# A change to a kernel

A Trainium2 kernel in Tile. Each change is traced through the code before it is run; then its result is given, and at the end why.

## The inputs

From the reference program:

~~~python
D_MODEL = 1024
BATCH = 1
SEQ = 1024
DEPTH = 2
CONV_WIDTH_MIX = D_MODEL // 2
CONV_GROUPS = 8
CONV_K = 3
DIFF_HEADS = 4
DIFF_HEAD_DIM = 64
DIFF_WIDTH = DIFF_HEADS * 2 * DIFF_HEAD_DIM
IN_WIDTH = 3 * CONV_WIDTH_MIX + 3 * DIFF_WIDTH
SPLITS = [CONV_WIDTH_MIX, 2 * CONV_WIDTH_MIX, 3 * CONV_WIDTH_MIX,
          3 * CONV_WIDTH_MIX + DIFF_WIDTH, 3 * CONV_WIDTH_MIX + 2 * DIFF_WIDTH]
Q_BLOCK = 128
ROPE_THETA = 10000.0
SUBLN_EPS = 1e-5
RWKV_HEAD = 64
RWKV_HEADS = D_MODEL // RWKV_HEAD
LORA_DECAY = 64
LORA_AAA = 64
LORA_MV = 32
LORA_GATE = 160
GN_EPS = 64e-5
D_FF = 2816
FFN_CONV_K = 3
DN_ALPHA = (2 * DEPTH) ** 0.25
DN_BETA = (8 * DEPTH) ** -0.25
LN_EPS = 1e-5
N_EVEN = (DEPTH + 1) // 2
N_ODD = DEPTH // 2
kernel_name = 'hybrid_shortconv_diffattn_rwkv7_deepnorm'
~~~

The reference program's inputs, by name, type and shape:

~~~text
x: float32 [1, 1024, 1024]
ev_w_in: float32 [1, 1024, 3072]
ev_conv_w: float32 [1, 3, 512]
ev_lam_q1: float32 [1, 64]
ev_lam_k1: float32 [1, 64]
ev_lam_q2: float32 [1, 64]
ev_lam_k2: float32 [1, 64]
ev_subln_g: float32 [1, 128]
ev_w_out: float32 [1, 1024, 1024]
rw_mix: float32 [1, 6, 1024]
rw_w_r: float32 [1, 1024, 1024]
rw_w_k: float32 [1, 1024, 1024]
rw_w_v: float32 [1, 1024, 1024]
rw_w_o: float32 [1, 1024, 1024]
rw_w0: float32 [1, 1024]
rw_w1: float32 [1, 1024, 64]
rw_w2: float32 [1, 64, 1024]
rw_a0: float32 [1, 1024]
rw_a1: float32 [1, 1024, 64]
rw_a2: float32 [1, 64, 1024]
rw_g1: float32 [1, 1024, 160]
rw_g2: float32 [1, 160, 1024]
rw_k_k: float32 [1, 1024]
rw_k_a: float32 [1, 1024]
rw_r_k: float32 [1, 16, 64]
rw_gn_g: float32 [1, 1024]
rw_gn_b: float32 [1, 1024]
rw_v0: float32 [0, 1024]
rw_v1: float32 [0, 1024, 32]
rw_v2: float32 [0, 32, 1024]
ffn_w_up: float32 [2, 1024, 5632]
ffn_conv_w: float32 [2, 3, 5632]
ffn_conv_b: float32 [2, 5632]
ffn_w_down: float32 [2, 2816, 1024]
ln1_g: float32 [2, 1024]
ln1_b: float32 [2, 1024]
ln2_g: float32 [2, 1024]
ln2_b: float32 [2, 1024]
~~~

## The kernel

This version passes the check below. Parts that the changes do not touch are left out, as marked.

~~~python
import math
from contextlib import ExitStack
import numpy as np
import concourse.bass as bass
import concourse.tile as tile
from concourse import mybir
from concourse._compat import with_exitstack
F32 = mybir.dt.float32
F32R = mybir.dt.float32r
AF = mybir.ActivationFunctionType
ALU = mybir.AluOpType
AX = mybir.AxisListType
P = 128
T = 1024
D = 1024
KT = D // P
FF = 2816
NC = FF // P
ALPHA = 4.0 ** 0.25
LN_EPS = 1e-5
GN_EPS = 64e-5
SUB_EPS = 1e-5
LAM_INIT = 0.8 - 0.6 * math.exp(-0.0)
DECAY_C = math.exp(-0.5)
NEG = -1.0e30
SOLVE_AHEAD = 300
# ... lines 27 to 36 left out
NPAR = _n
class Kern:
    def __init__(self, ctx, tc, ins, out):
# ... lines 40 to 43 left out
        self.pu = ctx.enter_context(tc.tile_pool(name="pu", bufs=40))
        self.pw = ctx.enter_context(tc.tile_pool(name="pw", bufs=6))
        self.pr = ctx.enter_context(tc.tile_pool(name="pr", bufs=2))
        self.ph = ctx.enter_context(tc.tile_pool(name="ph", bufs=2))
        self.ps = ctx.enter_context(tc.tile_pool(name="ps", bufs=4))
        self.pc = ctx.enter_context(tc.tile_pool(name="pc", bufs=1))
        self.pA = ctx.enter_context(tc.tile_pool(name="pA", bufs=2, space=bass.MemoryType.PSUM))
        self.pB = ctx.enter_context(tc.tile_pool(name="pB", bufs=4, space=bass.MemoryType.PSUM))
        self.pd = ctx.enter_context(tc.tile_pool(name="pd", bufs=1, space=bass.MemoryType.DRAM))
        self.par = self.pc.tile([P, NPAR], F32, name="par")
        nc.sync.dma_start(self.par, ins["par"])
        self.ident = self.pc.tile([P, P], F32, name="ident")
        nc.sync.dma_start(self.ident, ins["ident"])
        self.mhalf = self.pc.tile([P, 16], F32, name="mhalf")
        nc.vector.memset(self.mhalf, -0.5)
    def nm(self, s):
        self.uid += 1
        return f"{s}_{self.uid}"
    def U(self, s="u", dt=F32, shape=(P, 1024)):
        return self.pu.tile(list(shape), dt, tag="u", name=self.nm(s))
    def W(self, s="w", dt=F32R):
        return self.pw.tile([P, 1024], dt, tag="w", name=self.nm(s))
    def RAW(self, s="raw"):
        return self.pr.tile([P, 1024], F32, tag="raw", name=self.nm(s))
    def H(self, s="h"):
        return self.ph.tile([P, 512], F32, tag="h", name=self.nm(s))
    def S(self, w, s="s", tag=None, bufs=None):
        kw = {"bufs": bufs} if bufs else {}
        return self.ps.tile([P, w], F32, tag=tag or f"s{w}", name=self.nm(s), **kw)
    def A(self, s="psA"):
        return self.pA.tile([P, 1024], F32, tag="A", name=self.nm(s))
    def B(self, s="psB"):
        return self.pB.tile([P, 512], F32, tag="B", name=self.nm(s))
    def pc_(self, name, i=0):
        o, w = _cols[name]
        return self.par[:, o + i:o + i + 1]
    def split(self, raw, hi, lo):
        self.nc.scalar.copy(hi, raw)
        self.nc.vector.tensor_sub(lo, raw, hi.bitcast(F32))
    def load_split(self, src, alloc, s="w"):
        raw = self.RAW()
        self.nc.sync.dma_start(raw, src)
        hi, lo = alloc(s + "h", F32R), alloc(s + "l", F32R)
        self.split(raw, hi, lo)
        return hi, lo
    def mm3(self, ps, ah, al, bh, bl, first, last):
        nc = self.nc
        nc.tensor.matmul(ps, ah, bh, start=first, stop=False)
        nc.tensor.matmul(ps, ah, bl, start=False, stop=False)
        nc.tensor.matmul(ps, al, bh, start=False, stop=last)
    def split_half(self, src, s="x"):
        t = self.U(s, F32R)
        self.nc.scalar.copy(t[:, :512], src)
        self.nc.vector.tensor_sub(t[:, 512:], src, t[:, :512].bitcast(F32))
        return t
    def col_tile(self, ps, wh, wl, xs, h):
        for kt in range(KT):
            ks = slice(kt * P, kt * P + P)
            x = xs[h][kt]
            self.mm3(ps, wh[:, ks], wl[:, ks], x[:, :512], x[:, 512:], kt == 0, kt == KT - 1)
    def ln_stats(self, r):
        nc = self.nc
        st = self.S(12, "bst")
        for j in range(2):
            nc.vector.bn_stats(st[:, j * 6:j * 6 + 6], r[:, j * 512:j * 512 + 512])
        mv = self.S(2, "mv")
        nc.vector.bn_aggr(mv, st)
        rs = self.S(1, "rstd")
        nc.gpsimd.tensor_scalar(rs, mv[:, 1:2], 1.0, LN_EPS, ALU.mult, ALU.add)
        nc.gpsimd.tensor_tensor(rs, rs, self.mhalf[:, 0:1], op=ALU.pow)
        return mv, rs
    def ln_norm(self, r):
        mv, rs = self.ln_stats(r)
        self.nc.vector.tensor_scalar(r, r, mv[:, 0:1], rs, ALU.subtract, ALU.mult)
        return r
    def bc_row(self, src_row, scale=None):
        t = self.U("bc")
        self.nc.sync.dma_start(t, src_row.broadcast_to([P, D]))
        if scale is not None:
            self.nc.gpsimd.tensor_scalar(t, t, scale, 0.0, ALU.mult, ALU.add)
        return t
    def ln_affine(self, dst, z, gbc, bbc, eng):
        eng.tensor_tensor(dst, z, gbc, op=ALU.mult)
        eng.tensor_tensor(dst, dst, bbc, op=ALU.add)
    def to_channels(self, zs, half, gname, bname, xs=None, xf=None):
        nc = self.nc
        hs = slice(half * 512, half * 512 + 512)
        for kt in range(KT):
# ... lines 132 to 136 left out
            if xs is not None:
# ... lines 138 to 140 left out
                xs[half].append(x)
    def ffn(self, l, xs, acc, tail):
        nc = self.nc
        wup, wdn = self.ins["wup"], self.ins["wdn"]
# ... lines 145 to 223 left out
    def mixer0(self):
        nc, ins = self.nc, self.ins
        xs = [[], []]
        for kt in range(KT):
# ... lines 228 to 233 left out
        mneg = self.pc.tile([P, P], F32, tag="sq", name="mneg")
        ones = self.pc.tile([P, 1], F32, name="ones")
# ... lines 236 to 239 left out
        subg = self.pc.tile([P, 1], F32, name="subg")
# ... lines 241 to 244 left out
        lam = self.pc.tile([P, 4], F32, name="lam")
# ... lines 246 to 256 left out
        def proj_half(w, h):
            ps = self.B("pj")
            self.col_tile(ps, w[0], w[1], xs, h)
            return ps
# ... lines 261 to 319 left out
        def softmax_tile(hd, i, ats, sub):
            L = (i + 1) * P
# ... lines 322 to 386 left out
        def seq(*gens):
            for g in gens:
                yield from g
        def run_all(g):
            for _ in g:
                pass
        run_all(seq(qk_unit(0, 0), qk_unit(0, 1), v_unit(0)))
        for hd in range(4):
# ... lines 395 to 401 left out
    def token_operand(self, fs):
        ys = [[self.split_half(f[:, h * 512:h * 512 + 512], "y") for f in fs] for h in range(2)]
        def get(kt, t):
            y, o = ys[t // 4][kt], (t % 4) * P
            return y[:, o:o + P], y[:, 512 + o:512 + o + P]
        return get
    def rwkv(self, xf):
        nc, ins = self.nc, self.ins
        pc, pd = self.pc, self.pd
        par = self.par
        mixo = _cols["mix"][0]
        der = pc.tile([P, 80], F32, name="der")
# ... lines 414 to 420 left out
        ind = pc.tile([P, 2], F32, name="ind")
        nc.sync.dma_start(ind, ins["ind"])
        blk = pc.tile([P, P], F32, tag="sq", name="blk")
        nc.sync.dma_start(blk, ins["blk"])
        msk = pc.tile([P, P], F32, name="msk")
        nc.sync.dma_start(msk, ins["msk"])
        gc = pc.tile([64, 8, 2, 16], F32, name="gc")
        gateS = [pd.tile([4, P, T], F32, name=f"gateS{i}") for i in range(2)]
        vTS = [pd.tile([P, T], F32, name=f"vTS{i}") for i in range(8)]
        bvS = [pd.tile([4, P, T], F32, name=f"bvS{i}") for i in range(2)]
        vS = pd.tile([8, P, D], F32, name="vS")
        kS = [[pd.tile([4, P, 2, 512], F32, name=f"kS{q}_{i}") for i in range(2)] for q in range(4)]
        def variant(i, kt):
            xm = self.U("xm")
            nc.scalar.activation(xm, xf[kt], AF.Identity, scale=onem(i * 8 + kt))
            nc.vector.scalar_tensor_tensor(xm[:, 1:], xf[kt][:, :T - 1], self.pc_("mix", i * 8 + kt), xm[:, 1:], ALU.mult, ALU.add)
            return xm
# ... lines 438 to 454 left out
        nc.scalar.activation(gf, ga, AF.Tanh, scale=0.5)
# ... lines 456 to 459 left out
        nc.scalar.activation(gf2, gb, AF.Tanh, scale=0.5)
# ... lines 461 to 472 left out
        for ct in range(8):
# ... lines 474 to 495 left out
        def project(i, w, evac):
            xs = [[], []]
            for kt in range(KT):
                xm = variant(i, kt)
                for h in range(2):
                    xs[h].append(self.split_half(xm[:, h * 512:h * 512 + 512], "xv"))
            for ct in range(8):
                wh, wl = self.load_split(w[ct], self.W, "wp")
                ps = self.A("pr")
                for h in range(2):
                    self.col_tile(ps[:, h * 512:h * 512 + 512], wh, wl, xs, h)
                evac(ct, ps)
        def v_evac(ct, ps):
            f = self.U("vT")
            nc.scalar.copy(f, ps)
            nc.sync.dma_start(vTS[ct], f)
            o = self.U("vtok")
            for h in range(2):
                pt = self.B("vt")
                for j in range(4):
                    nc.tensor.transpose(pt[:, j * P:j * P + P], f[:, (h * 4 + j) * P:(h * 4 + j + 1) * P], self.ident)
                nc.scalar.copy(o[:, h * 512:h * 512 + 512], pt)
            nc.sync.dma_start(vS[:, :, ct * P:ct * P + P].rearrange("t p c -> p t c"), o.rearrange("p (t c) -> p t c", c=P))
        project(3, ins["wv"], v_evac)
        rT = []
        def r_evac(ct, ps):
            f = self.U("rT")
            nc.scalar.copy(f, ps)
            rT.append(f)
        project(0, ins["wr"], r_evac)
        def lora2_w(j, lo_first):
            raw = self.RAW()
            nc.sync.dma_start(raw, ins["lo2"][j])
            st, tmp = self.U("l2s", F32R), self.U("l2t", F32R)
            hi, lo = (slice(64, 128), slice(0, 64)) if lo_first else (slice(0, 64), slice(64, 128))
            nc.scalar.copy(tmp, raw)
            nc.scalar.copy(st[hi, :], raw[hi, :])
            nc.vector.tensor_sub(st[lo, :], raw[lo, :], tmp[lo, :].bitcast(F32))
            return st
# ... lines 535 to 537 left out
        nc.sync.dma_start(cmask, ins["cmask"].broadcast_to([P, T]))
        ch = lambda ap: ap.rearrange("p (c s) -> p c s", s=64)
        ch2 = lambda ap: ap.rearrange("p (c a s) -> p c a s", a=2, s=64)
        qac = lambda ap: ap.rearrange("p (q a c s) -> p q a c s", q=2, a=2, s=64)
        qc = lambda ap: ap.rearrange("p (q c s) -> p q c s", q=2, s=64)
        def lora2(st, rows, hi, cs):
            ps = self.A("l2")
            for h in range(2):
                hs = slice(h * 512, h * 512 + 512)
                nc.tensor.matmul(ps[:, hs], st[:, cs], hi[:, hs], start=True, stop=False)
                nc.tensor.matmul(ps[:, hs], st[rows, cs], hid[rows, hs], start=False, stop=True)
            return ps
        def k_evac(ct, psk):
# ... lines 551 to 563 left out
            nc.gpsimd.tensor_scalar(e1, e1, 0.5, 0.5, ALU.mult, ALU.add)
            nc.vector.tensor_tensor_scan(e2, cmask, e1, 0.0, ALU.mult, ALU.add)
            nc.scalar.activation(e1, e2, AF.Exp, scale=-DECAY_C)
            nc.scalar.activation(e2, e2, AF.Exp, scale=DECAY_C)
            for hd in range(2):
                nc.scalar.copy(gc[:, ct, hd, :], ch(e1)[hd * 64:hd * 64 + 64, :, 63])
            pss = self.B("ss")
            for t in range(8):
                nc.tensor.matmul(pss[:, 2 * t:2 * t + 2], sq[:, t * P:t * P + P], ind, start=True, stop=True)
            rs = self.S(16, "krs")
            nc.vector.tensor_scalar(rs, pss[:, :16], 1e-24, None, ALU.max)
# ... lines 575 to 594 left out
            for h in range(2):
                hs = slice(h * 512, h * 512 + 512)
                bv_ = ch2(bk[h])
                nc.vector.scalar_tensor_tensor(bv_[:, :, 0, :], ch(ta[:, hs]), 0.5, ch(e2[:, hs]), ALU.mult, ALU.mult)
                nc.vector.tensor_mul(bv_[:, :, 1, :], ch(kp[:, hs]), ch(e2[:, hs]))
            for h in range(2):
                for qq in range(2):
                    q = 2 * h + qq
                    for o, src in ((0, ar[h]), (1, bk[h])):
                        nc.sync.dma_start(kS[q][ct // 4][ct % 4, :, o], src[:, qq * 512:qq * 512 + 512])
            nc.vector.scalar_tensor_tensor(kp, kp, self.pc_("rk", ct), rT[ct], ALU.mult, ALU.mult)
# ... lines 606 to 614 left out
        ST = self.U("ST")
        nc.vector.memset(ST[0:64, :], 0.0)
        YS = [[pd.tile([P, 1024], F32, name=f"YS{q}_{i}") for i in range(2)] for q in range(4)]
        mbc = [msk[:, j * 64:j * 64 + 64].rearrange("p (o t) -> p o t", o=1).broadcast_to([P, 8, 64]) for j in range(2)]
        def load1(q, g):
            K4 = []
            for j in range(4):
                k4 = self.W("k4", F32)
                nc.sync.dma_start(k4, kS[q][g][j].rearrange("p k c -> p (k c)"))
                K4.append(k4)
            return K4
        def prepare1(q, g, u):
            K4, XS, AR = u["K4"], [], []
            tD = pd.tile([2, 32, 32, 32], F32, name=self.nm("tD"))
            for k in range(2):
                xs, ar = self.U("xs"), self.U("ar")
                for pi in range(2):
                    k4 = K4[2 * k + pi]
                    ps = self.A("am")
                    for hd in range(2):
                        rows = slice(hd * 64, hd * 64 + 64)
                        for c in range(4):
                            o = (hd * 4 + c) * P
                            nc.tensor.matmul(ps[:, o:o + P].rearrange("p (a t) -> p a t", a=2), k4[rows, 512 + c * P:640 + c * P], k4[rows, :512].rearrange("p (a c t) -> p a c t", a=2, t=64)[:, :, c, :], start=True, stop=True)
                    pv = ps.rearrange("p (h a t) -> p h a t", a=2, t=64)
                    for j, dst in ((0, xs), (1, ar)):
                        nc.vector.tensor_mul(dst[:, pi * 512:pi * 512 + 512].rearrange("p (h t) -> p h t", t=64), pv[:, :, j, :], mbc[j])
                    if pi == 0:
                        yield
                xv = xs.rearrange("p (h t) -> p h t", t=64)
                for b in range(2):
                    bs = slice(b * 32, b * 32 + 32)
                    nc.sync.dma_start(tD[b, k * 16:k * 16 + 16].rearrange("h s t -> s h t"), xv[bs, :, bs])
                XS.append(xs)
                AR.append(ar)
                yield
            u["XS"], u["AR"] = XS, AR
            BKT = []
            for k in range(2):
                bt = self.U("bkt")
                pt = self.A("bt")
                for pi in range(2):
                    for c in range(4):
                        o = pi * 512 + c * P
                        nc.tensor.transpose(pt[:, o:o + P], K4[2 * k + pi][:, 512 + c * P:640 + c * P], self.ident)
                nc.scalar.copy(bt, pt)
                BKT.append(bt)
                if k == 0:
                    G = self.U("G")
                    tDf = tD.rearrange("b h s t -> (b h) (s t)")
                    nc.sync.dma_start(G[0:64, :], tDf)
                    nc.sync.dma_start(G[64:128, :], tDf)
                    yield
            u["BKT"] = BKT
            R = self.U("R")
            Gv = G.rearrange("p (s t) -> p s t", t=32)
            Rv = R[:, :512].rearrange("p (j t) -> p j t", t=32)
            for pa in range(2):
                hp = slice(pa * 64, pa * 64 + 64)
                nc.vector.tensor_copy(Rv[hp], G[hp, :].rearrange("p (j a t) -> p j a t", a=2, t=32)[:, :, pa, :])
            for s in range(1, 31):
                nj, nt = (s + 1) // 2, 31 - s
                tv = R[:, 512:512 + nj * nt].rearrange("p (j t) -> p j t", t=nt)
                with self.tc.high_priority(SOLVE_AHEAD):
                    nc.vector.tensor_tensor(tv, Rv[:, :nj, s:s + 1].broadcast_to([P, nj, nt]),
                                            Gv[:, s:s + 1, s + 1:].broadcast_to([P, nj, nt]), op=ALU.mult)
                    nc.vector.tensor_add(Rv[:, :nj, s + 1:], Rv[:, :nj, s + 1:], tv)
                if s % 8 == 0:
                    yield
            for pa in range(2):
                nc.vector.memset(R[pa * 64:pa * 64 + 64, :512][:, pa::34], 1.0)
            nc.vector.tensor_copy(G[:, :512].rearrange("p (t j) -> p t j", j=16), Rv.rearrange("p j t -> p t j"))
            tT = pd.tile([2, 32, 16, 2, 32], F32, name=self.nm("tT"))
            tU = pd.tile([32, 32, 32], F32, name=self.nm("tU"))
            for pa in range(2):
                nc.sync.dma_start(tT[:, :, :, pa, :].rearrange("b h j t -> (b h) j t"), Rv[pa * 64:pa * 64 + 64])
                nc.sync.dma_start(tU[:, :, pa * 16:pa * 16 + 16], G[pa * 64:pa * 64 + 32, :512].rearrange("p (t j) -> p t j", j=16))
            u["tT"], u["tU"] = tT, tU
            yield
        def prepare2(q, g, u):
            XS, tT, tU = u["XS"], u["tT"], u["tU"]
            TT = self.U("TT")
            tv = TT.rearrange("p (h t) -> p h t", t=64)
            for k in range(2):
                nc.gpsimd.memset(tv[64 * k + 32:64 * k + 64, :, 0:32], 0.0)
                for b in range(2):
                    nc.sync.dma_start(tv[64 * k + 32 * b:64 * k + 32 * b + 32, :, b * 32:b * 32 + 32],
                                      tT[b, k * 16:k * 16 + 16].rearrange("h j a t -> (j a) h t"))
                nc.sync.dma_start(XS[k].rearrange("p (h t) -> p h t", t=64)[0:32, :, 0:32],
                                  tU[k * 16:k * 16 + 16].rearrange("h t j -> t h j"))
            u["TT"] = TT
            yield
            for k in range(2):
                pt = self.A("mg")
                r2 = slice(64 * k + 32, 64 * k + 64)
                for hh in range(16):
                    a = XS[k][:, hh * 64:hh * 64 + 64]
                    nc.tensor.matmul(pt[r2, hh * 32:hh * 32 + 32], a[0:32, 32:64], a[0:32, 0:32], start=True, stop=True)
                pm = self.H("pm")
                nc.vector.tensor_copy(pm[r2, :].rearrange("p (h j a) -> p h j a", a=2, j=16), pt[r2, :512].rearrange("p (h a j) -> p h j a", a=2, j=16))
                for hh in range(16):
                    nc.tensor.matmul(pt[0:32, 512 + hh * 32:544 + hh * 32], pm[r2, hh * 32:hh * 32 + 32], TT[r2, hh * 64 + 32:hh * 64 + 64], start=True, stop=True)
                nc.scalar.copy(tv[64 * k:64 * k + 32, :, 32:64], pt[0:32, 512:].rearrange("p (h t) -> p h t", t=32))
                yield
            for k in range(2):
                xv = XS[k].rearrange("p (i h t) -> p i h t", i=2, h=2)
                for hd in range(2):
                    nc.sync.dma_start(xv[0:64, :, hd], kS[q][g][2 * k:2 * k + 2, hd * 64:hd * 64 + 64, 0, 0:256].rearrange("i p t -> p i t"))
            SV, UV = [], []
            for k in range(2):
                sv, uv = self.U("sv"), self.U("uv")
                for t in (sv, uv):
                    nc.sync.dma_start(t[64:128, :].rearrange("p (a v) -> p a v", a=2),
                                      vS[2 * q + k, :, g * 512:g * 512 + 512].rearrange("(a s) v -> s a v", a=2))
                SV.append(sv)
                UV.append(uv)
            u["SV"], u["UV"] = SV, UV
            RB = []
            for hd in range(2):
                rb = self.U("rb")
                nc.sync.dma_start(rb[0:64, :].rearrange("p (i t) -> p i t", i=4),
                                  kS[q][g][:, hd * 64:hd * 64 + 64, 0, 256:512].rearrange("i p t -> p i t"))
                RB.append(rb)
            u["RB"] = RB
            yield
        def recur(q, g, u, pump, late):
            XS, AR, TT, BKT, RB, SV, UV = (u[n] for n in ("XS", "AR", "TT", "BKT", "RB", "SV", "UV"))
            O = self.U("O")
            nc.scalar.copy(SV[0][0:64, 0:512], ST[0:64, g * 512:g * 512 + 512])
            po = [None]
            def heads(sg, c):
                return [(i, hd, (i * 8 + hd * 4 + c) * 64, (c % 2) * 512 + sg * 256 + (i * 2 + hd) * 64) for i in range(2) for hd in range(2)]
            def output(c, sg):
                k, cc = c // 2, c % 2
                if cc == 0 and sg == 0:
                    po[0] = self.B("po")
                for n, (i, hd, o, vo) in enumerate(heads(sg, c)):
                    out = po[0][cc * 64:cc * 64 + 64, sg * 256 + n * 64:sg * 256 + n * 64 + 64]
                    ro = (2 * sg + i) * 256 + c * 64
                    nc.tensor.matmul(out, AR[sg][:, o:o + 64], UV[k][:, vo:vo + 64], start=True, stop=False)
                    nc.tensor.matmul(out, RB[hd][0:64, ro:ro + 64], SV[k][0:64, vo:vo + 64], start=False, stop=True)
                if cc == 1 and sg == 1:
                    nc.scalar.copy(O[:, k * 512:k * 512 + 512], po[0])
            for c in range(4):
                k, cc = c // 2, c % 2
                pss, xss = [], []
                for sg in range(2):
                    ps = self.B("sq")
                    rr = slice(sg * 64, sg * 64 + 64)
                    for n, (i, hd, o, vo) in enumerate(heads(sg, c)):
                        nc.tensor.matmul(ps[rr, n * 64:n * 64 + 64], XS[sg][:, o:o + 64], SV[k][:, vo:vo + 64], start=True, stop=True)
                    xs = self.S(256, "xs")
                    nc.scalar.copy(xs[rr, :], ps[rr, 0:256])
                    pss.append(ps)
                    xss.append(xs)
                late[0]()
                pump(3 * c)
                for sg in range(2):
                    rr = slice(sg * 64, sg * 64 + 64)
                    cols = slice(cc * 512 + sg * 256, cc * 512 + sg * 256 + 256)
                    for n, (i, hd, o, vo) in enumerate(heads(sg, c)):
                        nc.tensor.matmul(pss[sg][0:64, 256 + n * 64:320 + n * 64], TT[rr, o:o + 64], xss[sg][rr, n * 64:n * 64 + 64], start=True, stop=True)
                    nc.scalar.copy(UV[k][0:64, cols], pss[sg][0:64, 256:512])
                late[1]()
                pump(3 * c + 1)
                for sg in range(2):
                    cols = slice(cc * 512 + sg * 256, cc * 512 + sg * 256 + 256)
                    for n, (i, hd, o, vo) in enumerate(heads(sg, c)):
                        ob = i * 512 + c * P + hd * 64
                        nc.tensor.matmul(pss[sg][0:64, n * 64:n * 64 + 64], BKT[sg][:, ob:ob + 64], UV[k][:, vo:vo + 64], start=True, stop=True)
                    sm = self.S(256, "sm")
                    nc.vector.tensor_add(sm[0:64, :], pss[sg][0:64, 0:256], SV[k][0:64, cols])
                    if c < 3:
                        k2, c2 = (c + 1) // 2, (c + 1) % 2
                        dst = SV[k2][0:64, c2 * 512 + sg * 256:c2 * 512 + sg * 256 + 256]
                    else:
                        dst = ST[0:64, g * 512 + sg * 256:g * 512 + sg * 256 + 256]
                    gcv = gc[:, 4 * g + 2 * sg:4 * g + 2 * sg + 2, :, 4 * q + c:4 * q + c + 1].rearrange("p a h o -> p (a h) o").broadcast_to([64, 4, 64])
                    nc.vector.tensor_tensor(dst.rearrange("p (h v) -> p h v", v=64), sm[0:64, :].rearrange("p (h v) -> p h v", v=64), gcv, op=ALU.mult)
                late = [lambda c=c: output(c, 0), lambda c=c: output(c, 1)]
                pump(3 * c + 2)
            return O, late
        def finish(q, g, O):
# ... lines 798 to 807 left out
            Y = self.U("Y")
# ... lines 809 to 811 left out
            nc.vector.tensor_scalar(vr, vr, 1.0 / 64, GN_EPS, ALU.mult, ALU.add)
            nc.gpsimd.tensor_tensor(vr, vr, self.mhalf, op=ALU.pow)
            nc.gpsimd.tensor_tensor(Ov, Ov, bc(vr), op=ALU.mult)
            yield
            for j in range(2):
                pt = self.B("yt")
                for pi in range(2):
                    for k in range(2):
                        pr = 2 * j + pi
                        nc.tensor.transpose(pt[:, pi * 256 + k * P:pi * 256 + k * P + P], O[:, k * 512 + pr * P:k * 512 + pr * P + P], self.ident)
                for pi in range(2):
                    pr = 2 * j + pi
                    kt = 4 * g + pr
                    nc.scalar.activation(Y[:, pr * 256:pr * 256 + 256], pt[:, pi * 256:pi * 256 + 256], AF.Identity, scale=self.pc_("gng", kt), bias=self.pc_("gnb", kt))
                yield
            nc.gpsimd.tensor_tensor(Y, Y, bv, op=ALU.add)
            nc.gpsimd.tensor_tensor(Y, Y, gt, op=ALU.mult)
            nc.sync.dma_start(YS[q][g], Y)
            yield
        def drain(gen, n=1000, box=None):
            for _ in range(n):
                try:
                    next(gen)
                except StopIteration as e:
                    return e.value
        units = [(q, g) for q in range(4) for g in range(2)]
        n_u = len(units)
        U_ = [{} for _ in range(n_u)]
        none = iter(())
        p1 = lambda i: prepare1(*units[i], U_[i]) if i < n_u else none
        p2 = lambda i: prepare2(*units[i], U_[i]) if i < n_u else none
        def ld(i):
            if i < n_u:
                U_[i]["K4"] = load1(*units[i])
        ld(0)
        drain(p1(0))
        ld(1)
        drain(p2(0))
        drain(p1(1))
        ld(2)
        tail, late = none, [lambda: None] * 2
        for i, (q, g) in enumerate(units):
            g1, g2, tl = p1(i + 2), p2(i + 1), tail
            def pump(step):
                if step in (0, 5, 6, 7):
                    drain(g2, 1)
                if step in (0, 1, 2, 3, 4, 7, 8, 9, 10):
                    drain(g1, 1)
                if step == 8:
                    ld(i + 3)
                if step in (1, 3, 9, 10, 11):
                    drain(tl, 1)
            O, late = recur(q, g, U_[i], pump, late)
            drain(tl)
            drain(g2)
# ... lines 867 to 871 left out
        hl = [[self.load_split(YS[q][g], self.U, "yh") for g in range(2)] for q in range(4)]
        def get(kt, t):
            h, l = hl[t // 2][kt // 4]
            o = (kt % 4) * 256 + (t % 2) * P
            return h[:, o:o + P], l[:, o:o + P]
        return get
def build(tc, ins, out, stop=None):
    with ExitStack() as ctx:
        k = Kern(ctx, tc, ins, out)
        nc = k.nc
        def res_tail(alpha, tail):
            def f(t, r, dh, ps):
                ds_ = slice(dh * 512, dh * 512 + 512)
                nc.vector.scalar_tensor_tensor(r[:, ds_], r[:, ds_], alpha, ps, ALU.mult, ALU.add)
                if dh == 1:
                    tail(t, r)
            return f
# ... lines 889 to 901 left out
        r1["spill"] = [k.pd.tile([P, D], F32, name=f"resS{t}") for t in range(8)]
        k.ffn(0, r0["xs"], r0["acc"], tail)
        y1 = k.rwkv(r1["xf"])
        tail, r2 = k.make_tail("l2g", "l2b", (ins["lng"][2:3, :], ins["lnb"][2:3, :]), "hl")
# ... lines 906 to 912 left out
def pack(inputs):
# ... lines 914 to 917 left out
    o["xT"] = np.ascontiguousarray(x.T).reshape(KT, P, T)
    def cols(w):
        n = w.shape[1] // P
        return np.ascontiguousarray(w.reshape(KT, P, n, P).transpose(2, 1, 0, 3)).reshape(n, P, KT * P)
# ... lines 922 to 928 left out
    def lo1(w, reps):
        w = np.concatenate([w] * reps, axis=1)
        w = np.concatenate([w, w[:, :P - w.shape[1]]], axis=1) if w.shape[1] < P else w
        return np.ascontiguousarray(w.reshape(KT, P, P).transpose(1, 0, 2)).reshape(P, KT * P)
# ... lines 933 to 937 left out
    def put(name, a):
        a = np.asarray(a).reshape(-1, P).T
        c, w = _cols[name]
        assert a.shape[1] == w, (name, a.shape)
        par[:, c:c + w] = a
# ... lines 943 to 974 left out
def kernel(**inputs):
    import concourse.bacc as bacc
    from concourse.bass_utils import run_bass_kernel_spmd
    arrays = pack(inputs)
    nc = bacc.Bacc("TRN2", target_bir_lowering=False, num_devices=1)
    ins = {n: nc.dram_tensor(n, a.shape, mybir.dt.from_np(a.dtype), kind="ExternalInput").ap() for n, a in arrays.items()}
    out = nc.dram_tensor("out", (T, D), F32, kind="ExternalOutput").ap()
    with tile.TileContext(nc) as tc:
        build(tc, ins, out)
    r = run_bass_kernel_spmd(nc, [arrays], core_ids=[0])
    return r.results[0]["out"].reshape(1, T, D)
~~~

## The check

Each version is built for the chip and then run in the instruction-level simulator with its race detector on. The run must end, and the outputs must be finite and agree with the reference within bounds. A version can fail by a data race, a semaphore race, a deadlock, NaN or inf, wrong values, a read of memory that it has not written, or a refusal by the build. The simulator fills memory that was never written with NaN and refuses most reads of bytes that still belong to an earlier tile. Tile gives a tile its slot at its first write; tiles of one tag take their slots in the order in which the code first writes them, while other ready work may be reordered; a deadlock over slots is found when the kernel is built.

## Change 1, to the kernel above

~~~diff
--- before.py
+++ after.py
@@ -23,7 +23,6 @@
 LAM_INIT = 0.8 - 0.6 * math.exp(-0.0)
 DECAY_C = math.exp(-0.5)
 NEG = -1.0e30
-SOLVE_AHEAD = 300
 _cols = {}
 _n = 0
 for _name, _w in (
@@ -424,7 +423,10 @@
         nc.sync.dma_start(blk, ins["blk"])
         msk = pc.tile([P, P], F32, name="msk")
         nc.sync.dma_start(msk, ins["msk"])
-        gc = pc.tile([64, 8, 2, 16], F32, name="gc")
+        gc = pc.tile([P, 2, 2, 2, 16], F32, name="gc")
+        swap = pc.tile([P, P], F32, name="swap")
+        for h in range(2):
+            nc.scalar.copy(swap[:, h * 64:h * 64 + 64], self.ident[:, 64 - h * 64:128 - h * 64])
         gateS = [pd.tile([4, P, T], F32, name=f"gateS{i}") for i in range(2)]
         vTS = [pd.tile([P, T], F32, name=f"vTS{i}") for i in range(8)]
         bvS = [pd.tile([4, P, T], F32, name=f"bvS{i}") for i in range(2)]
@@ -540,6 +542,7 @@
         ch2 = lambda ap: ap.rearrange("p (c a s) -> p c a s", a=2, s=64)
         qac = lambda ap: ap.rearrange("p (q a c s) -> p q a c s", q=2, a=2, s=64)
         qc = lambda ap: ap.rearrange("p (q c s) -> p q c s", q=2, s=64)
+        half = lambda h: slice(h * 64, h * 64 + 64)
         def lora2(st, rows, hi, cs):
             ps = self.A("l2")
             for h in range(2):
@@ -566,7 +569,7 @@
             nc.scalar.activation(e1, e2, AF.Exp, scale=-DECAY_C)
             nc.scalar.activation(e2, e2, AF.Exp, scale=DECAY_C)
             for hd in range(2):
-                nc.scalar.copy(gc[:, ct, hd, :], ch(e1)[hd * 64:hd * 64 + 64, :, 63])
+                nc.scalar.copy(gc[half(ct % 4 // 2), ct // 4, ct % 2, hd, :], ch(e1)[hd * 64:hd * 64 + 64, :, 63])
             pss = self.B("ss")
             for t in range(8):
                 nc.tensor.matmul(pss[:, 2 * t:2 * t + 2], sq[:, t * P:t * P + P], ind, start=True, stop=True)
@@ -595,8 +598,9 @@
             for h in range(2):
                 hs = slice(h * 512, h * 512 + 512)
                 bv_ = ch2(bk[h])
-                nc.vector.scalar_tensor_tensor(bv_[:, :, 0, :], ch(ta[:, hs]), 0.5, ch(e2[:, hs]), ALU.mult, ALU.mult)
-                nc.vector.tensor_mul(bv_[:, :, 1, :], ch(kp[:, hs]), ch(e2[:, hs]))
+                fb = ct % 4 // 2
+                nc.vector.scalar_tensor_tensor(bv_[:, :, fb, :], ch(ta[:, hs]), 0.5, ch(e2[:, hs]), ALU.mult, ALU.mult)
+                nc.vector.tensor_mul(bv_[:, :, 1 - fb, :], ch(kp[:, hs]), ch(e2[:, hs]))
             for h in range(2):
                 for qq in range(2):
                     q = 2 * h + qq
@@ -613,81 +617,65 @@
             nc.sync.dma_start(bvS[ct // 4][ct % 4], vf)
         project(2, ins["wk"], k_evac)
         ST = self.U("ST")
-        nc.vector.memset(ST[0:64, :], 0.0)
+        nc.vector.memset(ST[:, 0:512], 0.0)
         YS = [[pd.tile([P, 1024], F32, name=f"YS{q}_{i}") for i in range(2)] for q in range(4)]
         mbc = [msk[:, j * 64:j * 64 + 64].rearrange("p (o t) -> p o t", o=1).broadcast_to([P, 8, 64]) for j in range(2)]
-        def load1(q, g):
-            K4 = []
+        def prepare1(q, g, u):
+            XS, AR, BKT = [], [], []
+            tD = pd.tile([2, 32, 32, 32], F32, name=self.nm("tD"))
             for j in range(4):
+                s, i = j // 2, j % 2
+                if i == 0:
+                    xs, ar, bt = self.U("xs"), self.U("ar"), self.U("bkt")
                 k4 = self.W("k4", F32)
                 nc.sync.dma_start(k4, kS[q][g][j].rearrange("p k c -> p (k c)"))
-                K4.append(k4)
-            return K4
-        def prepare1(q, g, u):
-            K4, XS, AR = u["K4"], [], []
-            tD = pd.tile([2, 32, 32, 32], F32, name=self.nm("tD"))
-            for k in range(2):
-                xs, ar = self.U("xs"), self.U("ar")
-                for pi in range(2):
-                    k4 = K4[2 * k + pi]
-                    ps = self.A("am")
-                    for hd in range(2):
-                        rows = slice(hd * 64, hd * 64 + 64)
-                        for c in range(4):
-                            o = (hd * 4 + c) * P
-                            nc.tensor.matmul(ps[:, o:o + P].rearrange("p (a t) -> p a t", a=2), k4[rows, 512 + c * P:640 + c * P], k4[rows, :512].rearrange("p (a c t) -> p a c t", a=2, t=64)[:, :, c, :], start=True, stop=True)
-                    pv = ps.rearrange("p (h a t) -> p h a t", a=2, t=64)
-                    for j, dst in ((0, xs), (1, ar)):
-                        nc.vector.tensor_mul(dst[:, pi * 512:pi * 512 + 512].rearrange("p (h t) -> p h t", t=64), pv[:, :, j, :], mbc[j])
-                    if pi == 0:
-                        yield
-                xv = xs.rearrange("p (h t) -> p h t", t=64)
-                for b in range(2):
-                    bs = slice(b * 32, b * 32 + 32)
-                    nc.sync.dma_start(tD[b, k * 16:k * 16 + 16].rearrange("h s t -> s h t"), xv[bs, :, bs])
-                XS.append(xs)
-                AR.append(ar)
+                ps = self.A("am")
+                for hd in range(2):
+                    rows = half(hd)
+                    for c in range(4):
+                        o = (hd * 4 + c) * P
+                        nc.tensor.matmul(ps[:, o:o + P].rearrange("p (a t) -> p a t", a=2), k4[rows, 512 + c * P:640 + c * P], k4[rows, :512].rearrange("p (a c t) -> p a c t", a=2, t=64)[:, :, c, :], start=True, stop=True)
+                pv = ps.rearrange("p (h a t) -> p h a t", a=2, t=64)
+                for a, dst in ((0, xs), (1, ar)):
+                    nc.vector.tensor_mul(dst[:, i * 512:i * 512 + 512].rearrange("p (h t) -> p h t", t=64), pv[:, :, a, :], mbc[a])
+                pt = self.B("bt")
+                for c in range(4):
+                    nc.tensor.transpose(pt[:, c * P:c * P + P], k4[:, 512 + c * P:640 + c * P], self.ident)
+                nc.scalar.copy(bt[:, i * 512:i * 512 + 512], pt)
+                if i == 1:
+                    xv = xs.rearrange("p (h t) -> p h t", t=64)
+                    for b in range(2):
+                        nc.sync.dma_start(tD[b, s * 16:s * 16 + 16].rearrange("h s t -> s h t"), xv[s * 64 + b * 32:s * 64 + b * 32 + 32, :, b * 32:b * 32 + 32])
+                    XS.append(xs)
+                    AR.append(ar)
+                    BKT.append(bt)
                 yield
-            u["XS"], u["AR"] = XS, AR
-            BKT = []
-            for k in range(2):
-                bt = self.U("bkt")
-                pt = self.A("bt")
-                for pi in range(2):
-                    for c in range(4):
-                        o = pi * 512 + c * P
-                        nc.tensor.transpose(pt[:, o:o + P], K4[2 * k + pi][:, 512 + c * P:640 + c * P], self.ident)
-                nc.scalar.copy(bt, pt)
-                BKT.append(bt)
-                if k == 0:
-                    G = self.U("G")
-                    tDf = tD.rearrange("b h s t -> (b h) (s t)")
-                    nc.sync.dma_start(G[0:64, :], tDf)
-                    nc.sync.dma_start(G[64:128, :], tDf)
-                    yield
-            u["BKT"] = BKT
+            u["XS"], u["AR"], u["BKT"] = XS, AR, BKT
+            G = self.U("G")
+            tDf = tD.rearrange("b h s t -> (b h) (s t)")
+            nc.sync.dma_start(G[0:64, :], tDf)
+            nc.sync.dma_start(G[64:128, :], tDf)
+            yield
             R = self.U("R")
             Gv = G.rearrange("p (s t) -> p s t", t=32)
             Rv = R[:, :512].rearrange("p (j t) -> p j t", t=32)
             for pa in range(2):
-                hp = slice(pa * 64, pa * 64 + 64)
-                nc.vector.tensor_copy(Rv[hp], G[hp, :].rearrange("p (j a t) -> p j a t", a=2, t=32)[:, :, pa, :])
-            for s in range(1, 31):
-                nj, nt = (s + 1) // 2, 31 - s
+                nc.vector.tensor_copy(Rv[half(pa)], G[half(pa), :].rearrange("p (j a t) -> p j a t", a=2, t=32)[:, :, pa, :])
+            for r in range(1, 31):
+                nj, nt = (r + 1) // 2, 31 - r
                 tv = R[:, 512:512 + nj * nt].rearrange("p (j t) -> p j t", t=nt)
-                with self.tc.high_priority(SOLVE_AHEAD):
-                    nc.vector.tensor_tensor(tv, Rv[:, :nj, s:s + 1].broadcast_to([P, nj, nt]),
-                                            Gv[:, s:s + 1, s + 1:].broadcast_to([P, nj, nt]), op=ALU.mult)
-                    nc.vector.tensor_add(Rv[:, :nj, s + 1:], Rv[:, :nj, s + 1:], tv)
-                if s % 8 == 0:
+                nc.vector.tensor_tensor(tv, Rv[:, :nj, r:r + 1].broadcast_to([P, nj, nt]),
+                                        Gv[:, r:r + 1, r + 1:].broadcast_to([P, nj, nt]), op=ALU.mult)
+                nc.vector.tensor_add(Rv[:, :nj, r + 1:], Rv[:, :nj, r + 1:], tv)
+                if r in (8, 16):
                     yield
             for pa in range(2):
-                nc.vector.memset(R[pa * 64:pa * 64 + 64, :512][:, pa::34], 1.0)
+                nc.vector.memset(R[half(pa), :512][:, pa::34], 1.0)
             nc.vector.tensor_copy(G[:, :512].rearrange("p (t j) -> p t j", j=16), Rv.rearrange("p j t -> p t j"))
             tT = pd.tile([2, 32, 16, 2, 32], F32, name=self.nm("tT"))
             tU = pd.tile([32, 32, 32], F32, name=self.nm("tU"))
             for pa in range(2):
-                nc.sync.dma_start(tT[:, :, :, pa, :].rearrange("b h j t -> (b h) j t"), Rv[pa * 64:pa * 64 + 64])
+                nc.sync.dma_start(tT[:, :, :, pa, :].rearrange("b h j t -> (b h) j t"), Rv[half(pa)])
                 nc.sync.dma_start(tU[:, :, pa * 16:pa * 16 + 16], G[pa * 64:pa * 64 + 32, :512].rearrange("p (t j) -> p t j", j=16))
             u["tT"], u["tU"] = tT, tU
             yield
@@ -695,102 +683,94 @@
             XS, tT, tU = u["XS"], u["tT"], u["tU"]
             TT = self.U("TT")
             tv = TT.rearrange("p (h t) -> p h t", t=64)
-            for k in range(2):
-                nc.gpsimd.memset(tv[64 * k + 32:64 * k + 64, :, 0:32], 0.0)
+            for s in range(2):
+                nc.gpsimd.memset(tv[64 * s + 32:64 * s + 64, :, 0:32], 0.0)
                 for b in range(2):
-                    nc.sync.dma_start(tv[64 * k + 32 * b:64 * k + 32 * b + 32, :, b * 32:b * 32 + 32],
-                                      tT[b, k * 16:k * 16 + 16].rearrange("h j a t -> (j a) h t"))
-                nc.sync.dma_start(XS[k].rearrange("p (h t) -> p h t", t=64)[0:32, :, 0:32],
-                                  tU[k * 16:k * 16 + 16].rearrange("h t j -> t h j"))
+                    nc.sync.dma_start(tv[64 * s + 32 * b:64 * s + 32 * b + 32, :, b * 32:b * 32 + 32],
+                                      tT[b, s * 16:s * 16 + 16].rearrange("h j a t -> (j a) h t"))
+                nc.sync.dma_start(XS[s].rearrange("p (h t) -> p h t", t=64)[s * 64:s * 64 + 32, :, 0:32],
+                                  tU[s * 16:s * 16 + 16].rearrange("h t j -> t h j"))
             u["TT"] = TT
             yield
-            for k in range(2):
-                pt = self.A("mg")
-                r2 = slice(64 * k + 32, 64 * k + 64)
-                for hh in range(16):
-                    a = XS[k][:, hh * 64:hh * 64 + 64]
-                    nc.tensor.matmul(pt[r2, hh * 32:hh * 32 + 32], a[0:32, 32:64], a[0:32, 0:32], start=True, stop=True)
-                pm = self.H("pm")
-                nc.vector.tensor_copy(pm[r2, :].rearrange("p (h j a) -> p h j a", a=2, j=16), pt[r2, :512].rearrange("p (h a j) -> p h j a", a=2, j=16))
-                for hh in range(16):
-                    nc.tensor.matmul(pt[0:32, 512 + hh * 32:544 + hh * 32], pm[r2, hh * 32:hh * 32 + 32], TT[r2, hh * 64 + 32:hh * 64 + 64], start=True, stop=True)
-                nc.scalar.copy(tv[64 * k:64 * k + 32, :, 32:64], pt[0:32, 512:].rearrange("p (h t) -> p h t", t=32))
-                yield
-            for k in range(2):
-                xv = XS[k].rearrange("p (i h t) -> p i h t", i=2, h=2)
-                for hd in range(2):
-                    nc.sync.dma_start(xv[0:64, :, hd], kS[q][g][2 * k:2 * k + 2, hd * 64:hd * 64 + 64, 0, 0:256].rearrange("i p t -> p i t"))
+            pt = self.A("mg")
+            pm = self.H("pm")
+            lo = [slice(64 * s, 64 * s + 32) for s in range(2)]
+            hi = [slice(64 * s + 32, 64 * s + 64) for s in range(2)]
+            for h in range(16):
+                for s in range(2):
+                    a = XS[s][:, h * 64:h * 64 + 64]
+                    nc.tensor.matmul(pt[hi[s], h * 32:h * 32 + 32], a[lo[s], 32:64], a[lo[s], 0:32], start=True, stop=True)
+            for s in range(2):
+                nc.vector.tensor_copy(pm[hi[s], :].rearrange("p (h j a) -> p h j a", a=2, j=16), pt[hi[s], :512].rearrange("p (h a j) -> p h j a", a=2, j=16))
+            yield
+            for h in range(16):
+                for s in range(2):
+                    nc.tensor.matmul(pt[lo[s], 512 + h * 32:544 + h * 32], pm[hi[s], h * 32:h * 32 + 32], TT[hi[s], h * 64 + 32:h * 64 + 64], start=True, stop=True)
+            for s in range(2):
+                nc.scalar.copy(tv[lo[s], :, 32:64], pt[lo[s], 512:].rearrange("p (h t) -> p h t", t=32))
+            yield
             SV, UV = [], []
-            for k in range(2):
+            RB = self.U("rb")
+            for s in range(2):
+                pairs = kS[q][g][2 * s:2 * s + 2, :, 0, :].rearrange("i (h p) t -> p (i h) t", h=2)
+                nc.sync.dma_start(XS[s][half(s), :].rearrange("p (n t) -> p n t", n=4), pairs[:, :, 0:256])
                 sv, uv = self.U("sv"), self.U("uv")
                 for t in (sv, uv):
-                    nc.sync.dma_start(t[64:128, :].rearrange("p (a v) -> p a v", a=2),
-                                      vS[2 * q + k, :, g * 512:g * 512 + 512].rearrange("(a s) v -> s a v", a=2))
+                    nc.sync.dma_start(t[half(1 - s), :].rearrange("p (c v) -> p c v", c=4),
+                                      vS[2 * q:2 * q + 2, :, g * 512 + s * 256:g * 512 + s * 256 + 256].rearrange("t (a s) v -> s (t a) v", a=2))
+                nc.sync.dma_start(RB[half(s), :].rearrange("p (n t) -> p n t", n=4), pairs[:, :, 256:512])
                 SV.append(sv)
                 UV.append(uv)
-            u["SV"], u["UV"] = SV, UV
-            RB = []
-            for hd in range(2):
-                rb = self.U("rb")
-                nc.sync.dma_start(rb[0:64, :].rearrange("p (i t) -> p i t", i=4),
-                                  kS[q][g][:, hd * 64:hd * 64 + 64, 0, 256:512].rearrange("i p t -> p i t"))
-                RB.append(rb)
-            u["RB"] = RB
+            u["SV"], u["UV"], u["RB"] = SV, UV, RB
             yield
         def recur(q, g, u, pump, late):
             XS, AR, TT, BKT, RB, SV, UV = (u[n] for n in ("XS", "AR", "TT", "BKT", "RB", "SV", "UV"))
             O = self.U("O")
-            nc.scalar.copy(SV[0][0:64, 0:512], ST[0:64, g * 512:g * 512 + 512])
+            for s in range(2):
+                nc.scalar.copy(SV[s][half(s), 0:256], ST[half(s), g * 256:g * 256 + 256])
             po = [None]
-            def heads(sg, c):
-                return [(i, hd, (i * 8 + hd * 4 + c) * 64, (c % 2) * 512 + sg * 256 + (i * 2 + hd) * 64) for i in range(2) for hd in range(2)]
-            def output(c, sg):
+            heads = [(n, s, half(s), n // 2, n % 2) for n in range(4) for s in range(2)]
+            def output(c, part):
                 k, cc = c // 2, c % 2
-                if cc == 0 and sg == 0:
+                if cc == 0 and part == 0:
                     po[0] = self.B("po")
-                for n, (i, hd, o, vo) in enumerate(heads(sg, c)):
-                    out = po[0][cc * 64:cc * 64 + 64, sg * 256 + n * 64:sg * 256 + n * 64 + 64]
-                    ro = (2 * sg + i) * 256 + c * 64
-                    nc.tensor.matmul(out, AR[sg][:, o:o + 64], UV[k][:, vo:vo + 64], start=True, stop=False)
-                    nc.tensor.matmul(out, RB[hd][0:64, ro:ro + 64], SV[k][0:64, vo:vo + 64], start=False, stop=True)
-                if cc == 1 and sg == 1:
+                for n in (2 * part, 2 * part + 1):
+                    outs = [po[0][half(cc ^ s), s * 256 + n * 64:s * 256 + n * 64 + 64] for s in range(2)]
+                    vo = c * 256 + n * 64
+                    for s in range(2):
+                        o = ((n // 2) * 8 + (n % 2) * 4 + c) * 64
+                        nc.tensor.matmul(outs[s], AR[s][:, o:o + 64], UV[s][:, vo:vo + 64], start=True, stop=False)
+                    for s in range(2):
+                        nc.tensor.matmul(outs[s], RB[half(s), n * 256 + c * 64:n * 256 + c * 64 + 64], SV[s][half(s), vo:vo + 64], start=False, stop=True)
+                if cc == 1 and part == 1:
                     nc.scalar.copy(O[:, k * 512:k * 512 + 512], po[0])
             for c in range(4):
-                k, cc = c // 2, c % 2
-                pss, xss = [], []
-                for sg in range(2):
-                    ps = self.B("sq")
-                    rr = slice(sg * 64, sg * 64 + 64)
-                    for n, (i, hd, o, vo) in enumerate(heads(sg, c)):
-                        nc.tensor.matmul(ps[rr, n * 64:n * 64 + 64], XS[sg][:, o:o + 64], SV[k][:, vo:vo + 64], start=True, stop=True)
-                    xs = self.S(256, "xs")
-                    nc.scalar.copy(xs[rr, :], ps[rr, 0:256])
-                    pss.append(ps)
-                    xss.append(xs)
+                cols = slice(c * 256, c * 256 + 256)
+                ps = self.B("sq")
+                for n, s, F, i, hd in heads:
+                    o = (i * 8 + hd * 4 + c) * 64
+                    nc.tensor.matmul(ps[F, n * 64:n * 64 + 64], XS[s][:, o:o + 64], SV[s][:, c * 256 + n * 64:c * 256 + n * 64 + 64], start=True, stop=True)
+                xs = self.S(256, "xs")
+                nc.scalar.copy(xs, ps[:, 0:256])
                 late[0]()
                 pump(3 * c)
-                for sg in range(2):
-                    rr = slice(sg * 64, sg * 64 + 64)
-                    cols = slice(cc * 512 + sg * 256, cc * 512 + sg * 256 + 256)
-                    for n, (i, hd, o, vo) in enumerate(heads(sg, c)):
-                        nc.tensor.matmul(pss[sg][0:64, 256 + n * 64:320 + n * 64], TT[rr, o:o + 64], xss[sg][rr, n * 64:n * 64 + 64], start=True, stop=True)
-                    nc.scalar.copy(UV[k][0:64, cols], pss[sg][0:64, 256:512])
+                for n, s, F, i, hd in heads:
+                    o = (i * 8 + hd * 4 + c) * 64
+                    nc.tensor.matmul(ps[F, 256 + n * 64:320 + n * 64], TT[F, o:o + 64], xs[F, n * 64:n * 64 + 64], start=True, stop=True)
+                for s in range(2):
+                    nc.scalar.copy(UV[s][half(s), cols], ps[half(s), 256:512])
                 late[1]()
                 pump(3 * c + 1)
-                for sg in range(2):
-                    cols = slice(cc * 512 + sg * 256, cc * 512 + sg * 256 + 256)
-                    for n, (i, hd, o, vo) in enumerate(heads(sg, c)):
-                        ob = i * 512 + c * P + hd * 64
-                        nc.tensor.matmul(pss[sg][0:64, n * 64:n * 64 + 64], BKT[sg][:, ob:ob + 64], UV[k][:, vo:vo + 64], start=True, stop=True)
-                    sm = self.S(256, "sm")
-                    nc.vector.tensor_add(sm[0:64, :], pss[sg][0:64, 0:256], SV[k][0:64, cols])
-                    if c < 3:
-                        k2, c2 = (c + 1) // 2, (c + 1) % 2
-                        dst = SV[k2][0:64, c2 * 512 + sg * 256:c2 * 512 + sg * 256 + 256]
-                    else:
-                        dst = ST[0:64, g * 512 + sg * 256:g * 512 + sg * 256 + 256]
-                    gcv = gc[:, 4 * g + 2 * sg:4 * g + 2 * sg + 2, :, 4 * q + c:4 * q + c + 1].rearrange("p a h o -> p (a h) o").broadcast_to([64, 4, 64])
-                    nc.vector.tensor_tensor(dst.rearrange("p (h v) -> p h v", v=64), sm[0:64, :].rearrange("p (h v) -> p h v", v=64), gcv, op=ALU.mult)
+                for n, s, F, i, hd in heads:
+                    o = i * 512 + c * P + hd * 64
+                    nc.tensor.matmul(ps[F, n * 64:n * 64 + 64], BKT[s][:, o:o + 64], UV[s][:, c * 256 + n * 64:c * 256 + n * 64 + 64], start=True, stop=True)
+                sm = self.S(256, "sm")
+                for s in range(2):
+                    F = half(s)
+                    nc.vector.tensor_add(sm[F, :], ps[F, 0:256], SV[s][F, cols])
+                    dst = SV[s][F, c * 256 + 256:c * 256 + 512] if c < 3 else ST[F, g * 256:g * 256 + 256]
+                    gcv = gc[F, g, :, :, 4 * q + c:4 * q + c + 1].rearrange("p a h o -> p (a h) o").broadcast_to([64, 4, 64])
+                    nc.vector.tensor_tensor(dst.rearrange("p (h v) -> p h v", v=64), sm[F, :].rearrange("p (h v) -> p h v", v=64), gcv, op=ALU.mult)
                 late = [lambda c=c: output(c, 0), lambda c=c: output(c, 1)]
                 pump(3 * c + 2)
             return O, late
@@ -818,7 +798,7 @@
                 for pi in range(2):
                     for k in range(2):
                         pr = 2 * j + pi
-                        nc.tensor.transpose(pt[:, pi * 256 + k * P:pi * 256 + k * P + P], O[:, k * 512 + pr * P:k * 512 + pr * P + P], self.ident)
+                        nc.tensor.transpose(pt[:, pi * 256 + k * P:pi * 256 + k * P + P], O[:, k * 512 + pr * P:k * 512 + pr * P + P], swap if j else self.ident)
                 for pi in range(2):
                     pr = 2 * j + pi
                     kt = 4 * g + pr
@@ -840,25 +820,17 @@
         none = iter(())
         p1 = lambda i: prepare1(*units[i], U_[i]) if i < n_u else none
         p2 = lambda i: prepare2(*units[i], U_[i]) if i < n_u else none
-        def ld(i):
-            if i < n_u:
-                U_[i]["K4"] = load1(*units[i])
-        ld(0)
         drain(p1(0))
-        ld(1)
         drain(p2(0))
         drain(p1(1))
-        ld(2)
         tail, late = none, [lambda: None] * 2
         for i, (q, g) in enumerate(units):
             g1, g2, tl = p1(i + 2), p2(i + 1), tail
             def pump(step):
                 if step in (0, 5, 6, 7):
                     drain(g2, 1)
-                if step in (0, 1, 2, 3, 4, 7, 8, 9, 10):
+                if step in (0, 1, 2, 3, 4, 7, 8, 9):
                     drain(g1, 1)
-                if step == 8:
-                    ld(i + 3)
                 if step in (1, 3, 9, 10, 11):
                     drain(tl, 1)
             O, late = recur(q, g, U_[i], pump, late)
~~~

### Trace

1. The hunks in diff order.
- `SOLVE_AHEAD` and its `high_priority` block go.
- `gc` becomes [P,2,2,2,16], and a new constant `swap` [P,P] is added.
- `half` is added, and the `gc` writes are re-indexed.
- k_evac puts the two parts of `bk` in an order given by `fb`.
- `ST` uses 128 partitions × 512 columns.
- `load1` is gone. prepare1 loads each `k4` itself, "bt" moves from tag A to tag B, and loop `s` becomes `r`.
- prepare2 uses one "mg" and one `pm` for both s, with one `RB` tile. `SV`/`UV` are indexed by s instead of by token tile.
- recur uses one `ps`, `xs` and `sm` per chunk.
- finish transposes with `swap` for j=1.
- pump drops step 10 for g1 and drops the `ld` calls.

2. `gc`. Is every byte that is read also written? The write is `gc[half(ct % 4 // 2), ct // 4, ct % 2, hd, :]`. ct=0 goes to partitions 0-63, g 0, i 0; ct=3 to 64-127, g 0, i 1; ct=7 to 64-127, g 1, i 1. Every slot is met once, with 16 chunk ends each. The read `gc[F, g, :, :, 4*q+c:...]` merges a (stride 32) with h (stride 16), which is a regular step, and broadcasts to [64,4,64]. Space: `gc` was 256 fp32 and is now 128, so 512 bytes go; `swap` adds 512. The sum is unchanged.

3. `fb`. For ct%4 in 0,1 the b part sits in a=0; for 2,3 it sits in a=1. k4 columns 512+c*128 give 128 stationary columns, so for s=1 the b rows of "am" land on partitions 64-127 and the k rows on 0-63. `mbc` multiplies by `msk`, whose filling in pack is left out. The swap needs both halves of `msk` to hold the same mask. Both b and k pair with the same a or r under one causal mask, which makes that plausible, but no printed line shows it.

4. prepare1. tD takes `xv[s*64+b*32 : +32, :, b*32:+32]`: for s=1, rows 64-95 and 96-127, the b part. This agrees with step 3. `bt` halves are written at i=0 (columns 0-511) and i=1 (512-1023), each from its own B tile of 512 fp32, one bank. "am" keeps hd=0 in bank 0 and hd=1 in bank 1, so its two row tiles stay in separate banks. G is loaded after all four tD DMAs were issued, and Tile orders the DRAM accesses. The solve loop's yields are now r=8 and 16.

5. Does g1 finish? Yields: four for j, one after G, two in the loop, one last, making eight. The pump steps 0,1,2,3,4,7,8,9 are eight. `u["tT"]` is set before the eighth yield. Next unit's p2 therefore finds its entries. g2 has four yields against steps 0,5,6,7, and it is drained afterwards as well.

6. Slots. Tag A has two: "mg" lives from step 5 to 6, and g1 takes no A tile between those. Tag B has four: `ps` for a chunk, `po` over two chunks, and "bt" or "yt", which are read out in the same generator step. At most three are live. `RB` falls from two U tiles to one, and `k4` needs one W tile at a time. No slot cycle appears.

7. "mg". Phase 1, s=0: operands on partitions 0-31, output `pt[32:64]`; s=1: operands 64-95, output `pt[96:128]`, both in bank 0. Phase 2: operands at 32 and 96, outputs at 0-31 and 64-95, bank 1. Row starts 0/32/64/96 are legal. Could two row tiles in one bank collide? The Trainium skill's PSUM page quotes a vendor rule against different row tiles in one bank at a time, yet its measured collision between row tiles is in one bank × quadrant, with each partition's bank a separate RAM. Here row 0 meets only quadrant 1, row 64 only quadrant 3, row 32 only 0, row 96 only 2. By the measured clause there is no collision; the stricter bank-only reading remains a risk.

8. prepare2 loads. `pairs` turns "i (h p) t" into "p (i h) t": i's stride is twice h's, so they merge. For n=i*2+hd the destination column n*256+c*64 equals `(i*8+hd*4+c)*64`, the index recur uses. XS[s][half(s)] receives the a part after "mg" has read it; Tile orders that overwrite. `vS[2*q:2*q+2]` gives (t a) = chunk c, stride 64 rows, also mergeable. v goes to half(1-s), matching the k rows of step 3.

9. recur, c=0. SV[s][half(s),0:256] comes from ST (memset on all 128 partitions in columns 0-511), the other half from the DMA. All of ps[:,0:256] is written by s=0 and s=1 together before `nc.scalar.copy(xs, ...)`. TT[F] and xs[F] have equal starts; row tile 0 writes quadrants 0-1, row tile 64 quadrants 2-3. UV[s][half(s), cols] is written before the BKT matmul reads all 128 rows. c=1 reads columns 256-511 that c=0's `dst` wrote. c=3 writes ST[F, g*256:+256], read by the next q. DVE inputs both start at F.

10. output accumulation. For each n, AR s=0 starts in half(cc), AR s=1 starts in half(cc^1), then both RB matmuls accumulate. Does the second start clear the first group's bits? PSUM's zero region is the bank × the quadrants written, as the Trainium skill has it. The halves differ, so the first group's bits stay. RB's row tiles 0 and 64 write different halves; full-row matmuls stand between chunks.

11. `swap`. Its columns 0-63 are ident columns 64-127 and the reverse, both written before use. s=1 rows of `po` are at half(cc^1), so O has tokens exchanged for pr=2,3, that is, j=1. `in.T @ swap` gives out[m,n]=in[(n+64)%128,m], restoring the order. The Trainium skill describes a transpose as a matmul with the identity operand, out = in.T @ identity; on that formula a permutation is honoured. It does not say whether a non-identity is accepted. The visible normalisation is per row and head, indifferent to row order; part of finish is left out.

12. Weighing. Indices, slots and layouts agree throughout. The riskiest accesses are the two row tiles in one bank, closed by the distinct quadrants of `F`, `lo` and `hi`, and the transpose by `swap`, closed by the product formula. A pass is forecast, with some weight on a bank conflict or on wrong values.

Verdict before the run: it passes the check (chance of passing: 77 in 100).

### Result

The version failed with a data race.

~~~text
PsumBankConflict: PSUM bank conflict (core 0): PE WRITE(po_1811_11865) and the earlier PE WRITE(po_1811_11865) both use PSUM bank 5, partitions 64-95, and nothing orders them: the earlier instruction is PE instruction #7404 and engine PE is only synchronized with PE instructions through #7388. PSUM collision: two Tensor Engine matmuls from different row tiles (stationary operands at SBUF partitions 64 and 0, tiling mode 64x64) write the same PSUM bank quadrant (partitions 64-127 and 64-127) without ordering. The PE array runs different row tiles of one tiling mode concurrently; on trn2 this is NRT error 1004 (PSUM_COLLISION) at 4 or more fp32 columns per matmul and silently wrong sums at 1-2 columns.
Prior Instruction I-11912 :  PE Matmult out=[dt.float32@po_1811_11865_set+33216:[[512, 64], [1, 64]]] in=[dt.float32@sv_1763_11575_set+65728:[[1024, 64], [1, 64]], dt.float32@rb_1760_11567_set+66304:[[1024, 64], [1, 64]]] start_tensor_calc=False stop_tensor_calc=True tile_size=(64, 64) tile_position=(64, 64) 
Current Instruction I-11978 :  PE Matmult out=[dt.float32@po_1811_11865_set+32768:[[512, 64], [1, 64]]] in=[dt.float32@sv_1761_11569_set+256:[[1024, 64], [1, 64]], dt.float32@rb_1760_11567_set+64:[[1024, 64], [1, 64]]] start_tensor_calc=False stop_tensor_calc=True tile_size=(64, 64) tile_position=(0, 64) 
~~~

## Trying a fix

The message names two RB matmuls on `po`. The prior one has out +33216 = 64*512+448, so s=1, n=3; its `rb` offset 66304 = 65536+768 gives c=0. It runs from row tile 64 into partitions 64-127. The current one has out +32768, `sv` +256 and `rb` +64, so c=1, s=0, n=0: row tile 0, the same quadrants. `half(cc ^ s)` exchanges the halves when cc turns, while both chunks share one bank. Full-row matmuls between them are only in queue order; PE is synchronized through #7388, the prior is #7404. A repair can tie each row tile to fixed quadrants of `po`. Output at `half(s)`, with cc moved to the columns, does this; the copies to `O` then restore token order, so `swap` becomes wrong and goes. `ps` and "mg" already keep fixed quadrants, "am" separate banks.

~~~diff
--- before.py
+++ after.py
@@ -425,7 +425,4 @@
         nc.sync.dma_start(msk, ins["msk"])
         gc = pc.tile([P, 2, 2, 2, 16], F32, name="gc")
-        swap = pc.tile([P, P], F32, name="swap")
-        for h in range(2):
-            nc.scalar.copy(swap[:, h * 64:h * 64 + 64], self.ident[:, 64 - h * 64:128 - h * 64])
         gateS = [pd.tile([4, P, T], F32, name=f"gateS{i}") for i in range(2)]
         vTS = [pd.tile([P, T], F32, name=f"vTS{i}") for i in range(8)]
@@ -736,5 +733,5 @@
                     po[0] = self.B("po")
                 for n in (2 * part, 2 * part + 1):
-                    outs = [po[0][half(cc ^ s), s * 256 + n * 64:s * 256 + n * 64 + 64] for s in range(2)]
+                    outs = [po[0][half(s), cc * 256 + n * 64:cc * 256 + n * 64 + 64] for s in range(2)]
                     vo = c * 256 + n * 64
                     for s in range(2):
@@ -744,5 +741,7 @@
                         nc.tensor.matmul(outs[s], RB[half(s), n * 256 + c * 64:n * 256 + c * 64 + 64], SV[s][half(s), vo:vo + 64], start=False, stop=True)
                 if cc == 1 and part == 1:
-                    nc.scalar.copy(O[:, k * 512:k * 512 + 512], po[0])
+                    for a in range(2):
+                        for s in range(2):
+                            nc.scalar.copy(O[half(a), k * 512 + s * 256:k * 512 + s * 256 + 256], po[0][half(s), a * 256:a * 256 + 256])
             for c in range(4):
                 cols = slice(c * 256, c * 256 + 256)
@@ -799,5 +798,5 @@
                     for k in range(2):
                         pr = 2 * j + pi
-                        nc.tensor.transpose(pt[:, pi * 256 + k * P:pi * 256 + k * P + P], O[:, k * 512 + pr * P:k * 512 + pr * P + P], swap if j else self.ident)
+                        nc.tensor.transpose(pt[:, pi * 256 + k * P:pi * 256 + k * P + P], O[:, k * 512 + pr * P:k * 512 + pr * P + P], self.ident)
                 for pi in range(2):
                     pr = 2 * j + pi
~~~

Row tile 0 now writes only partitions 0-63 of `po` and row tile 64 only 64-127, in both chunks. The four 64 by 256 copies read every written byte and fill `O` in the first kernel's order. Two copies cross partition halves, as the `gc` copies already do. Tile counts stay the same and `swap` frees 512 bytes per partition. What remains is a later fault hidden by this one, such as the mask rows in the left-out packing. Chance of passing: 87 in 100.

The patched version passed the check.

The run confirms that tying each row tile to one half of `po` clears the conflict and that the values and the left-out mask packing hold, in the simulator only, since the patched version was not run on a chip. The patch cures the fault without adding order between the matmuls. It gives up `swap` and the single evacuating copy of `po`, now four. No run tested `swap` or the crossing copies alone. No further printed place needs mending.

## Why change 1 failed

The message states the deciding rule: two row tiles of one tiling mode may not write the same bank and quadrant without ordering. The Trainium skill's PSUM page measures the same collision. Disjoint columns did not lift it here: the two reported writes go to columns 448-511 and 0-63 of `po`. Tile adds nothing beyond queue order between two PE writes to one tile. Before the change, `RB[hd][0:64, ...]` kept every such matmul on row tile 0, whichever half it wrote.

Whether a chip is harmed is unclear: overlapping pairs collide, but the code puts 128-row `AR` matmuls before the later write. The scheduled order is not printed, and nothing shown settles whether those separate the two.

The trace in hindsight. Step 10 went wrong. Its clause "RB's row tiles 0 and 64 write different halves" compares s=0 with s=1 inside one chunk only, while `po` is allocated only when `cc == 0 and part == 0` and serves two chunks. Writing out `half(cc ^ s)` for both values of `cc` would have shown it. Its second clause, "full-row matmuls stand between chunks", took intervening matmuls for ordering; the checker did not accept it.

Step 7 had stated the right bank × quadrant rule, but for "mg" alone. Step 12 then closed the risk by "distinct quadrants of `F`, `lo` and `hi`", which leaves out `cc ^ s`. Step 11's question about `swap` is not settled: no run shows it, and the patched version drops it. Step 3's open point about the mask is borne out by the pass, which keeps the exchanged b and k rows.

To carry over. When a change spreads matmuls over row tiles, list for each bank of each PSUM tile every pair of stationary start partition and output quadrant across all loop trips that share the tile; a quadrant of one bank reached from two row tiles of one tiling mode needs an ordering stronger than PE queue order.
